# A change to a kernel

A Trainium2 kernel in raw Bass. Each change is traced through the code before it is run; then its result is given, and at the end why.

## The inputs

From the reference program:

~~~python
D_MODEL = 1024
BATCH = 1
SEQ = 512
DEPTH = 1
DEC_BATCH = 8
DEC_SEQ = 4
PAST_LEN = 2048
PAGE_SIZE = 128
HEAD_DIM = 64
NSA_HEADS = 8
NSA_KV_HEADS = 2
NSA_REP = NSA_HEADS // NSA_KV_HEADS
CMP_STRIDE = 16
CMP_BLOCK = 2 * CMP_STRIDE
CMP_HIDDEN = 2 * HEAD_DIM
SEL_BLOCK = 64
SEL_TOPN = 16
NSA_WINDOW = 512
NSA_QBLOCK = 64
DIL_HEADS = 4
DIL_CONFIGS = ((128, 1), (512, 4), (2048, 16))
N_DIL = 3
DIL_QBLOCK = 128
ROPE_THETA = 500000.0
ROPE_DIM = HEAD_DIM // 4
N_GROUPS = 4
EXPERTS_PER_GROUP = 8
N_EXPERTS = N_GROUPS * EXPERTS_PER_GROUP
EXPERT_TOPK = 2
EXPERT_FF = 256
MOE_BLOCK = 128
RMS_EPS = 1e-6
NSA_Q_DIM = NSA_HEADS * HEAD_DIM
NSA_KV_DIM = NSA_KV_HEADS * HEAD_DIM
DIL_DIM = DIL_HEADS * HEAD_DIM
SPLIT_POINTS = (NSA_Q_DIM,
                NSA_Q_DIM + 6 * NSA_KV_DIM,
                NSA_Q_DIM + 6 * NSA_KV_DIM + 3 * NSA_HEADS,
                NSA_Q_DIM + 6 * NSA_KV_DIM + 3 * NSA_HEADS + 3 * N_DIL * DIL_DIM)
~~~

The reference program's inputs, by name, type and shape:

~~~text
x_prompt: float32 [1, 512, 1024]
x_sample: float32 [8, 4, 1024]
cache_nsa_paged: float32 [1, 160, 128, 4, 2, 64]
cache_nsa_win: float32 [1, 8, 512, 2, 2, 64]
cache_dil_w128: float32 [1, 8, 128, 2, 4, 64]
cache_dil_w512: float32 [1, 8, 512, 2, 4, 64]
cache_dil_w2048: float32 [1, 8, 2048, 2, 4, 64]
page_table: int32 [8, 16]
norm_mix: float32 [1, 1024]
w_in: float32 [1, 1024, 5656]
cmp_pe_k: float32 [1, 32, 64]
cmp_w1_k: float32 [1, 2048, 128]
cmp_w2_k: float32 [1, 128, 64]
cmp_pe_v: float32 [1, 32, 64]
cmp_w1_v: float32 [1, 2048, 128]
cmp_w2_v: float32 [1, 128, 64]
w_branch_nsa: float32 [1, 512, 1024]
w_branch_dil: float32 [1, 256, 1024]
w_out: float32 [1, 1024, 1024]
norm_ffn: float32 [1, 1024]
router_grp_w: float32 [1, 1024, 4]
router_grp_b: float32 [1, 4]
router_exp_w: float32 [1, 1024, 32]
router_exp_b: float32 [1, 32]
expert_w_up: float32 [1, 32, 1024, 512]
expert_w_down: float32 [1, 32, 256, 1024]
norm_final: float32 [1024]
~~~

## The kernel

This version passes the check below. Parts that the changes do not touch are left out, as marked.

~~~python
import concourse.bass as bass
from concourse import mybir
from contextlib import ExitStack
import numpy as np
F32, I32, BF16 = mybir.dt.float32, mybir.dt.int32, mybir.dt.bfloat16
ALU, ACT, AX = mybir.AluOpType, mybir.ActivationFunctionType, mybir.AxisListType
P = 128
D = 1024
KD = D // P
TP, BS, SS = 512, 8, 4
TS = BS * SS
T = TP + TS
NT = TP // P
ROWS = [P] * NT + [TS]
HD, NH, KVH, REP = 64, 8, 2, 4
DH = 4
PAST, PAGE, NPAGE = 2048, 128, 16
STRIDE, CBLK = 16, 32
NCH = PAST // STRIDE
NCH_P = TP // STRIDE
QD, KVD, GD, DD = NH * HD, KVH * HD, 3 * NH, DH * HD
# ... lines 22 to 28 left out
HALF = 8
EPS = 1e-6
NEG = -1e30
FLOOR = -1e29
# ... lines 33 to 39 stand in the diff
MAXTURNS = -(-MAXBLK // PER_TURN)
MAXBLK = MAXTURNS * PER_TURN
MAXOVER = MAXBLK - NE
RING = 3
FIXED = NE // 2 - 2
SLOTS = MAXBLK * BLK
SCALE = HD ** -0.5
# ... lines 47 to 53 left out
    _c += _n
# ... lines 55 to 61 stand in the diff
def col_q(g):
# ... lines 63 to 65 left out
class Link:
    def __init__(self, eng, sem, base=None):
        self.eng, self.sem, self.base, self.n = eng, sem, base, 0
    def __call__(self, ins):
        self.n += 1
        ins.then_inc(self.sem, 1)
        if self.base is None:
            self.eng.wait_ge(self.sem, self.n)
        else:
            self.eng.wait_ge(self.sem, self.base + self.n + CREDIT)
# ... lines 76 to 86 left out
def bc(ap, axis, shape):
    return ap.unsqueeze(axis).to_broadcast(shape)
class Program:
    def __init__(self, nc, ins, consts, outs, ctx):
        self.nc, self.i, self.c, self.o, self.ctx = nc, ins, consts, outs, ctx
        self.uncredited = []
        self.used = []
    def sb(self, ctx, name, shape, dt=F32):
        return ctx.enter_context(self.nc.sbuf_tensor(name, shape, dt))
    def place_at(self, name, shape, dt=F32, skip=0):
        return self.nc.alloc_sbuf_tensor_at(name, shape, dt, offset=-(-self.nc.sbuf_base // 32) * 32 + skip)
    def parts_place(self, name, shape, skip=0):
        return self.place_at(name, shape, F32R, skip)
    def ps(self, ctx, name, shape):
        return ctx.enter_context(self.nc.psum_tensor(name, shape, F32))
    def sem(self, name):
        self.used.append(self.nc.alloc_semaphore(name=name))
        return self.used[-1]
# ... lines 105 to 109 left out
            def _(sp):
                sp.nop()
# ... lines 112 to 117 left out
            def _(sp):
                for s in self.uncredited:
                    sp.sem_inc(s, CREDIT)
        self.uncredited = []
    def norm_transpose(self, tag, xt, h, sq, gain, s_x, s_gain, hT, h_store=None, on_sync=None, on_pool=None,
                       s_ident=None, split=None):
# ... lines 124 to 163 left out
                def _(pool):
                    if on_pool is not None:
                        on_pool(pool)
# ... lines 167 to 272 left out
                def _(act):
                    with act.Fori(0, TURNS) as i:
                        for u in range(2):
                            copies(act, 0, act.copy, s_act, u, i)
                    copies(act, 0, act.copy, s_act, 0, TURNS)
                @block.gpsimd
                def _(pool):
                    self.bias_steps[0](pool)
# ... lines 281 to 331 left out
                    def put(dst, src):
                        self.n_rows_out += 1
                        sp.dma_start(dst, src).then_inc(self.s_rows_out, 16)
# ... lines 335 to 477 left out
        s_x = [self.sem(f"x_loaded{t}") for t in range(NT + 1)]
        s_id, s_gain, s_eps = self.sem("identity_loaded"), self.sem("gain_loaded"), self.sem("eps_and_zeros_ready")
# ... lines 480 to 485 left out
            def _(sp):
                for t in range(NT + 1):
                    sp.dma_start(rows[:ROWS[t], t, 0:D], self.x_src[t]).then_inc(s_x[t], 16)
            @block.scalar
            def _(act):
                act.dma_start(gain, self.i["norm_mix"][0].partition_broadcast(P)).then_inc(s_gain, 16)
                act.dma_start(self.ident[:, :], self.c["ident"]).then_inc(s_id, 16)
            @block.vector
            def _(dve):
                dve.memset(self.eps[:, :], EPS).then_inc(s_eps, 1)
                dve.memset(self.w2k[:, :, :], 0.0).then_inc(s_eps, 1)
# ... lines 497 to 555 left out
    def r(self, name):
        a, n = R_AT[name]
        return self.rs[:, a:a + n]
# ... lines 559 to 561 left out
    def compress_buffers(self, s, tag, n, tp, hp, kp, s_tp, s_ev, tp_per=8, ev_per=4):
# ... lines 563 to 565 left out
        b["s_h"] = [self.lsem(f"{tag}_hidden_summed{j}") for j in range(4)]
# ... lines 567 to 573 left out
        def transposes(kg):
            src_ready(kg)
            for half in range(2):
                pe.wait_ge(b["s_ev"][half], e0 + kg + CREDIT)
                for jj in range(4):
                    ins = pe.transpose(b["tp"][half][:, jj * n:(jj + 1) * n], src(kg, 4 * half + jj),
                                       self.ident[:n, :n])
                ins.then_inc(b["s_tp"], 1)
# ... lines 582 to 1077 left out
                def _(pe):
                    for c in range(C):
                        if c >= 2:
                            pe.wait_ge(s_ev, c - 1)
                        for t in range(NT):
                            ins = pe.transpose(tp[:, c % 2, t * P:(t + 1) * P], o_tok[:, t, c * P:(c + 1) * P], self.ident[:, :])
                        ins.then_inc(s_tp, 1)
                @block.vector
                def _(dve):
                    dve.wait_ge(self.s_pages, 8 * 16)
                    dve.tensor_scalar(ix[:, 1, :], ix[:, 0, :], float(PAGE // STRIDE), self.k("chunk_in_page"),
                                      ALU.mult, ALU.add).then_inc(s_ix, 1)
                    for c in range(C):
                        dve.wait_ge(s_tp, c + 1)
                        dve.tensor_copy(oT[:, c, 0:TP], tp[:, c % 2, :]).then_inc(s_ev, 1)
    def dilated_buffers(self):
        at = (self.nc.sbuf_top - 4 * 4 * SS * 2 * DD) // 32 * 32
# ... lines 1095 to 1124 left out
                def _(sp):
                    self.load_group1(sp, 0)
# ... lines 1127 to 1189 left out
                def _(pool):
                    pool.tensor_copy(self.vnew[:, 0:KVD], rows[:TS, t, C_VS:C_VS + KVD]).then_inc(s_vn, 1)
                    pool.tensor_copy(self.vnew[:, KVD:2 * KVD], rows[:TS, t, C_VW:C_VW + KVD]).then_inc(s_vn, 1)
                    for g in range(3):
                        c = col_q(g) + 2 * DD
                        pool.tensor_copy(self.vnew[:, 2 * KVD + g * DD:2 * KVD + (g + 1) * DD],
                                         rows[:TS, t, c:c + DD]).then_inc(s_vn, 1)
# ... lines 1197 to 1416 left out
    def sample_nsa(self, oT):
# ... lines 1418 to 1421 left out
        NB = PAST // 64
# ... lines 1423 to 1637 left out
                        link(dve.tensor_tensor(big[:, 1, :], big[:, 1, :], k("before"), ALU.mult))
# ... lines 1639 to 1672 left out
    def mix_places(self):
        at = -(-self.nc.sbuf_base // 32) * 32
        places = []
# ... lines 1676 to 1679 left out
    def load_w_up(self, sp, wu, slot, e):
        up = self.i["expert_w_up"][0]
        for u in range(2):
            sp.dma_start(wu[slot][:, u], up[bass.ds(e[u], 1)].rearrange("o (p k) f -> p (o k) f", p=P)).then_inc(self.s_wu[slot], 16)
    def load_w_down(self, sp, wd, slot, e):
# ... lines 1685 to 1700 stand in the diff
            s_r = [self.sem(f"mx_{name}_gated") for name in ("nsa", "dil")]
            s_v = self.sem("mx_mixed")
            s_wo = self.sem("mx_w_out_loaded")
            s_x = self.sem("mx_x_loaded")
# ... lines 1705 to 1715 stand in the diff
# ... lines 1716 to 1724 left out
                    sp.dma_start(wo[:, :, :], self.i["w_out"][0].rearrange("(k p) c -> p k c", p=P)).then_inc(s_wo, 16)
                    for t in range(NT + 1):
# ... lines 1727 to 1743 stand in the diff
                        if m % HK == 0:
                            pe.wait_ge(s_w[m // HK], 32)
                        for p, (c0, n) in enumerate(products):
                            if m >= 2:
                                pe.wait_ge(s_r[p], m - 1)
                            for half in range(2):
                                for k in range(n):
# ... lines 1751 to 1774 stand in the diff
                        if m > 0:
                            dve.wait_ge(s_v, m)
# ... lines 1777 to 1781 left out
# ... lines 1782 to 1800 stand in the diff
        gh = sb("g_onehot", [P, NTT, NG])
        ge = sb("group_logits", [P, NTT, NG, EPG])
        e8 = sb("e_logits", [P, NTT, EPG])
# ... lines 1804 to 1813 stand in the diff
        posn = sb("slot", [P, NTT, NE])
        over = sb("over", [P, NTT, NE])
        df = sb("dest_f", [P, 2, NTT])
        be = sb("block_expert_f", [1, MAXOVER, NE])
# ... lines 1818 to 1863 stand in the diff
                    act.activation(gx[:, :, :], gx[:, :, :], ACT.Exp).then_inc(s_e, 1)
                    act.wait_ge(s_sub, 2)
                    act.activation(sc[:, 5, :], sc[:, 5, :], ACT.Exp).then_inc(s_e, 1)
                @block.vector
                def _(dve):
                    link = Link(dve, s_d)
                    tt, ts, red = dve.tensor_tensor, dve.tensor_scalar, dve.tensor_reduce
                    def first_of_max(onehot, value, top, cand, order, n):
                        sh = [P, NTT, n]
                        link(red(top, value, AX.X, ALU.max))
                        link(tt(cand, value, bc(top, 2, sh), ALU.is_equal))
# ... lines 1875 to 1883 stand in the diff
                    link(tt(ge[:, :, :, :], lg[:, :, NG:L].rearrange("p t (g e) -> p t g e", g=NG),
# ... lines 1885 to 1887 left out
                    link(dve.scalar_tensor_tensor(e8[:, :, :], eh[:, 0], NEG, e8[:, :, :], ALU.mult, ALU.add))
# ... lines 1889 to 1900 stand in the diff
                    link(tt(sc[:, 4, :], sc[:, 4, :], sc[:, 3, :], ALU.mult))
                    link(dve.reciprocal(wt[:, 0, :], sc[:, 4, :]))
# ... lines 1903 to 1911 stand in the diff
                    link(red(st[:, :], sq[:, :, :], AX.X, ALU.add))
                    tt(en[:, :], st[:, :], nb[:, :], ALU.add)
                    link(dve.scalar_tensor_tensor(fs[:, :], st[:, :], float(BLK), r("over_slot"), ALU.mult, ALU.add))
                    link(tt(over[:, :, :], over[:, :, :], bc(fs[:, :], 1, [P, NTT, NE]), ALU.mult))
                    link(tt(posn[:, :, :], posn[:, :, :], over[:, :, :], ALU.add))
# ... lines 1917 to 1923 stand in the diff
                    link(tt(tf[:, :], r("block_no")[0:1, 0:MAXOVER:PER_TURN], en[0:1, NE - 1:NE].to_broadcast([1, MAXOVER // PER_TURN]), ALU.is_lt))
                    link(red(tn[:, :], tf[:, :], AX.X, ALU.add))
                    link(ts(tn[:, :], tn[:, :], 1.0, None, ALU.add))
# ... lines 1927 to 1949 stand in the diff
            tp = self.ps(s, "ex_tp", [P, 2, 512])
# ... lines 1951 to 1961 stand in the diff
# ... lines 1962 to 1968 left out
            s_y = [self.sem(f"ex_y_stored{q}") for q in range(2)]
# ... lines 1970 to 1976 left out
            with nc.Block() as block:
# ... lines 1978 to 2005 left out
                def _(pool):
# ... lines 2007 to 2012 left out
                    def scatter(pair, rows):
# ... lines 2014 to 2018 left out
                        pool.indirect_dma_start(self.y_d, bass.IndirectOffsetOnAxis(ap=rows, axis=0), ys[:, q, :], None,
                                                bounds_check=2 * T - 1, oob_is_err=False).then_inc(s_y[q], 16)
                    def gather_counted(pair):
# ... lines 2022 to 2024 left out
                        pool.tensor_copy(ix[:, q, :], table[:, bass.ds(p, 1), :].rearrange("p o x -> p (o x)")).then_inc(s_ix, 1)
# ... lines 2026 to 2028 left out
                    def scatter_counted(pair):
                        p, q, k, slot, use = pair
                        pool.wait_ge(s_y[q], 16 * k + 16)
                        pool.nop(nofuse=True)
                        pool.tensor_copy(iy[:, q, :], table[:, bass.ds(p, 1), :].rearrange("p o x -> p (o x)")).then_inc(s_iy, 1)
                        pool.wait_ge(s_iy, p - FIXED + 3 + CREDIT)
# ... lines 2035 to 2048 stand in the diff
                            gather(fixed(p + 4), table[:, p + 4, 0:1])
# ... lines 2050 to 2055 left out
                    for q in range(2):
                        pool.wait_ge(s_y[q], 16 * m + 16 * (FIXED // 2) + 16)
# ... lines 2058 to 2158 left out
                def _(dve):
                    def gate(pair):
                        p, q, k, slot, use = pair
                        dve.wait_ge(s_sl, p + 1 + CREDIT)
                        dve.tensor_tensor(ac[:, q, :], sl[:, q, :], up_ps[:, q, FF:2 * FF], ALU.mult).then_inc(s_ac, 1)
                    def copy_h(pair):
                        p, q, k, slot, use = pair
                        dve.wait_ge(s_t0, p + 1 + CREDIT)
                        dve.tensor_copy(hT[:, q, 0:4, :], half_h[0]).then_inc(s_hd, 1)
                    def copy_y(pair):
                        p, q, k, slot, use = pair
# ... lines 2170 to 2176 stand in the diff
                        if p + 1 < FIXED:
# ... lines 2178 to 2190 left out
    def finish(self, x2, wt):
# ... lines 2192 to 2194 left out
        with ExitStack() as s:
            yg = self.sb(s, "fi_y", [P, NT + 1, 2, D])
            gain = self.sb(s, "fi_gain", [P, D])
            sq = self.sb(s, "fi_sq", [P, D])
            ms = self.sb(s, "fi_ms", [P, 2, NT + 1])
# ... lines 2200 to 2207 left out
                    def norm(t):
                        n = ROWS[t]
                        dve.wait_ge(s_r, t + 1)
                        link(dve.reciprocal(ms[:n, 1, t:t + 1], ms[:n, 0, t:t + 1]))
                        dve.scalar_tensor_tensor(x2[:n, t, :], x2[:n, t, :], ms[:n, 1, t:t + 1], gain[:n, :],
                                                 ALU.mult, ALU.mult).then_inc(s_o, 1)
# ... lines 2214 to 2258 left out
    def put(name, parts):
        a, n = MASK_AT[name]
        masks[:, a:a + n] = np.concatenate(parts, 1)
# ... lines 2262 to 2271 left out
    def put(name, a):
        c, n = K_AT[name]
        out[:a.shape[0], c:c + n] = a.reshape(a.shape[0], n)
# ... lines 2275 to 2282 left out
    tok_d = seq * SS + step_d
    put("row_tok", tok[:, None] == np.arange(16)[None])
    put("row_tok_d", (tok_d[:, None] == np.arange(16)[None]) & used[:, None])
    tt = np.arange(TS)[:, None, None]
# ... lines 2287 to 2306 left out
def route_constants():
    out = np.zeros((P, R_WIDTH), np.float32)
    def put(name, a):
        c, n = R_AT[name]
        out[:, c:c + n] = a
    r = np.arange(P)[:, None]
    put("g_order", NG - np.arange(NG)[None])
# ... lines 2314 to 2320 stand in the diff
    put("e_no", np.arange(NE)[None])
# ... lines 2322 to 2325 left out
def decoder_layer(nc, ins, consts, outs):
    with ExitStack() as ctx:
        p = Program(nc, ins, consts, outs, ctx)
# ... lines 2329 to 2335 stand in the diff
        p.n_rows_out = 0
        p.ident = p.sb(ctx, "ident", [P, P])
        p.eps = p.sb(ctx, "eps", [P, 1])
# ... lines 2339 to 2346 stand in the diff
        sample_place = p.sb(sample, "sample_place", [P, max(2 * KD * WCH, K_WIDTH + 4 * P + 8 * TS + 4 * KVD + 3 * DD)])
        at = 0
# ... lines 2349 to 2373 left out
        QR = (NT + 1) * QD
        w_upper = p.parts_place("w_in_upper", [P, 2, KD, WCH])
        p.merge_w_upper = p.parts_place("merge_w_upper", [P, MERGE_RING, KD, P], skip=4 * QR)
        place = p.sb(rows_life, "qrot_and_o_tok", [P, QR + NT * (QD + DD)])
# ... lines 2378 to 2381 left out
        with ExitStack() as source:
            pc_src = p.sb(source, "prompt_cmp_source", [NCH_P, 4, STRIDE, HD])
            hT = p.sb(source, "hT_upper", [P, KD, T], F32R)
            with ExitStack() as s:
# ... lines 2386 to 2388 left out
                s_w, s_x, s_gain, beside, tables_loaded = p.first_loads(rows, gain, w)
                split = (hT_rest, lambda t: rows[:, t, 0:KD * ROWS[t]].rearrange("p (k r) -> p k r", k=KD))
                p.norm_transpose("mix", rows[:, :, 0:D], rows[:, :, D:2 * D], rows[:, 2, 2 * D:3 * D], gain,
                                 s_x, s_gain, hT, split=split, **beside)
# ... lines 2393 to 2405 left out
        sample.close()
# ... lines 2407 to 2438 stand in the diff
    ("nsa_rows_prompt", (1, 1, TP, 4, KVH, HD)), ("nsa_rows_sample", (1, BS, SS, 4, KVH, HD)),
# ... lines 2440 to 2452 left out
    arrays, ins, consts, outs = {}, {}, {}, {}
# ... lines 2454 to 2456 left out
        ins[name] = nc.dram_tensor(f"in_{name}", a.shape, mybir.dt.from_np(a.dtype), kind="ExternalInput").ap()
# ... lines 2458 to 2466 left out
~~~

## The check

Each version is built for the chip and then run in the instruction-level simulator with its race detector on. The run must end, and the outputs must be finite and agree with the reference within bounds. A version can fail by a data race, a semaphore race, a deadlock, NaN or inf, wrong values, a read of memory that it has not written, or a refusal by the build. The simulator fills memory that was never written with NaN and refuses most reads of bytes that still belong to an earlier tile.

## Change 1, to the kernel above

~~~diff
--- before.py
+++ after.py
@@ -33,7 +33,7 @@
 NG, EPG, NE, FF = 4, 8, 32, 256
 BLK = 64
 PER_TURN = 4
-NOBODY = 1 << 20
+NOBODY = 1 << 12
 MAXOVER = (2 * T - 1) // BLK
 MAXBLK = NE + MAXOVER
 MINTURNS = NE // PER_TURN
@@ -55,7 +55,8 @@
 K_WIDTH = _c
 R_AT, _c = {}, 0
 for _name, _n in (("g_order", NG), ("e_order", EPG), ("is_token", NT + 1), ("token_id", 4 * (NT + 1)), ("ones", P), ("earlier", P),
-                  ("e_before", NE * NE), ("block_no", MAXOVER), ("e_no", NE), ("e_slot", NE), ("over_slot", NE)):
+                  ("e_before", NE * NE), ("block_no", MAXOVER), ("e_no", NE), ("e_slot", NE), ("over_slot", NE),
+                  ("limits", 8), ("block_from", MAXBLK + 1), ("place", BLK)):
     R_AT[_name] = (_c, _n)
     _c += _n
 R_WIDTH = _c
@@ -1685,16 +1686,21 @@
         down = self.i["expert_w_down"][0]
         for u in range(2):
             sp.dma_start(wd[slot][:, u], down[bass.ds(e[u], 1)].rearrange("o (p c) f -> p (o c) f", p=P)).then_inc(self.s_wd[slot], 16)
-    def mix(self, oT, x2, gain, places, wu, wd):
+    def mix(self, oT, x2, gain, places, wu, wd, h2T, h2, sq, lg):
         nc = self.nc
         HT = T // 2
         HK = KD // 2
+        QT = D // 4
+        L = NG + NE
+        LAST = 2 * NT
         products = [(0, 4), (4, 2)]
         with ExitStack() as s:
             w, sg, pr = places
             mixT = self.sb(s, "mx_mixT", [P, KD, T])
             wo = self.sb(s, "mx_w_out", [P, KD, D])
+            ms = self.sb(s, "ffn_ms", [P, 2, NT + 1])
             ps = self.ps(s, "mx_ps", [P, 8, 512])
+            logits = ps[:, 3, 0:(NT + 1) * L].rearrange("p (t l) -> p t l", l=L)
             s_w = [self.sem(f"mx_branch_w_loaded{h}") for h in range(2)]
             s_g = [self.sem(f"mx_gates_loaded{h}") for h in range(2)]
             s_p = [self.sem(f"mx_{name}_summed") for name in ("nsa", "dil")]
@@ -1705,11 +1711,20 @@
             s_mt = self.sem("mx_residual_summed")
             s_xr = self.sem("mx_x2_ready")
             s_gain = self.sem("ffn_gain_loaded")
-            self.s_router = self.sem("router_inputs_loaded")
-            s_z = self.sem("no_token_ready")
-            self.s_zs = self.sem("slots_cleared")
+            s_router = self.sem("router_inputs_loaded")
+            s_sq, s_rms = self.sem("ffn_squares_summed"), self.sem("ffn_rms_ready")
+            s_h, s_st = self.sem("ffn_h_ready"), self.sem("ffn_h_stored")
+            s_tp = self.sem("ffn_transposed")
+            s_ev = [self.sem("ffn_hT_by_dve"), self.sem("ffn_hT_by_act")]
+            s_pad = self.sem("ffn_hT_padded")
+            s_l = self.sem("rt_logits_summed")
+            s_dve = self.sem("ffn_dve_chain")
+            self.s_hz = self.sem("ex_h_zeroed")
+            self.s_rb = self.sem("rt_ones_and_earlier_cast")
             self.s_wu = [self.sem(f"ex_w_up_loaded{pair}") for pair in range(RING)]
             self.s_wd = [self.sem(f"ex_w_down_loaded{pair}") for pair in range(RING)]
+            def turned(t, half):
+                return ps[:, 4 + 2 * (t % 2) + half, :].rearrange("p (a r) -> p a r", a=4)
             with nc.Block() as block:
                 @block.sync
                 def _(sp):
@@ -1727,17 +1742,24 @@
                         sp.dma_start(x2[:ROWS[t], t, :], self.x_src[t]).then_inc(s_x, 16)
                     sp.dma_start(gain[:, :], self.i["norm_ffn"][0].partition_broadcast(P)).then_inc(s_gain, 16)
                     wr, bias = self.wr, self.router_bias
-                    sp.dma_start(wr[:, :, 0:NG], self.i["router_grp_w"][0].rearrange("(k p) g -> p k g", p=P)).then_inc(self.s_router, 16)
-                    sp.dma_start(wr[:, :, NG:NG + NE], self.i["router_exp_w"][0].rearrange("(k p) g -> p k g", p=P)).then_inc(self.s_router, 16)
-                    sp.dma_start(bias[:, 0:NG], self.i["router_grp_b"][0].partition_broadcast(P)).then_inc(self.s_router, 16)
-                    sp.dma_start(bias[:, NG:NG + NE], self.i["router_exp_b"][0].partition_broadcast(P)).then_inc(self.s_router, 16)
-                    sp.dma_start(self.rs[:, :], self.c["route"]).then_inc(self.s_router, 16)
-                    sp.wait_ge(s_z, 1)
-                    sp.dma_start(self.tok_d.rearrange("(p c) o -> p (c o)", p=P), self.no_token[:, :]).then_inc(self.s_zs, 16)
+                    sp.dma_start(wr[:, :, 0:NG], self.i["router_grp_w"][0].rearrange("(k p) g -> p k g", p=P)).then_inc(s_router, 16)
+                    sp.dma_start(wr[:, :, NG:NG + NE], self.i["router_exp_w"][0].rearrange("(k p) g -> p k g", p=P)).then_inc(s_router, 16)
+                    sp.dma_start(bias[:, 0:NG], self.i["router_grp_b"][0].partition_broadcast(P)).then_inc(s_router, 16)
+                    sp.dma_start(bias[:, NG:NG + NE], self.i["router_exp_b"][0].partition_broadcast(P)).then_inc(s_router, 16)
+                    sp.dma_start(self.rs[:, :], self.c["route"]).then_inc(s_router, 16)
                     sp.wait_ge(s_v, KD)
-                    for pair in range(2):
-                        self.load_w_up(sp, wu, pair, (2 * pair, 2 * pair + 1))
-                        self.load_w_down(sp, wd, pair, (2 * pair, 2 * pair + 1))
+                    self.load_w_up(sp, wu, 0, (0, 1))
+                    self.load_w_down(sp, wd, 0, (0, 1))
+                    for t in range(NT + 1):
+                        sp.wait_ge(s_h, t + 1)
+                        sp.dma_start(self.h2_d[t * P:t * P + ROWS[t], :], h2[:ROWS[t], t % 3, :]).then_inc(s_st, 16)
+                    sp.wait_ge(s_st, 16 * (NT + 1))
+                    sp.wait_ge(s_mt, LAST + 1)
+                    self.load_w_up(sp, wu, 2, (4, 5))
+                    self.load_w_down(sp, wd, 2, (4, 5))
+                    sp.wait_ge(s_l, 1)
+                    self.load_w_up(sp, wu, 1, (2, 3))
+                    self.load_w_down(sp, wd, 1, (2, 3))
                 @block.tensor
                 def _(pe):
                     for m in range(KD):
@@ -1751,24 +1773,89 @@
                                     ins = pe.matmul(ps[:, 4 * (m % 2) + 2 * p + half, 0:HT], w[:, c0 + k, m * P:(m + 1) * P],
                                                     oT[:, c0 + k, half * HT:(half + 1) * HT], start=k == 0, stop=k == n - 1)
                             ins.then_inc(s_p[p], 1)
+                    def residual(n):
+                        t, half = divmod(n, 2)
+                        if n >= 3:
+                            pe.wait_ge(s_xr, n - 2)
+                        for k in range(KD):
+                            if n == 0:
+                                pe.wait_ge(s_v, k + 1)
+                            if n < LAST:
+                                ins = pe.matmul(ps[:, n % 3, :], mixT[:, k, t * P:(t + 1) * P],
+                                                wo[:, k, half * 512:(half + 1) * 512], start=k == 0, stop=k == KD - 1)
+                                continue
+                            for j in range(4):
+                                ins = pe.matmul(ps[32 * j:32 * j + 32, n % 3, 0:QT], mixT[:, k, TP:T],
+                                                wo[:, k, j * QT:(j + 1) * QT], start=k == 0, stop=k == KD - 1)
+                        ins.then_inc(s_mt, 1)
+                    def transposes(t):
+                        n = ROWS[t]
+                        pe.wait_ge(s_h, t + 1)
+                        if t >= 2:
+                            pe.wait_ge(s_ev[0], t - 1)
+                            pe.wait_ge(s_ev[1], t - 1)
+                        for k in range(KD):
+                            ins = pe.transpose(turned(t, k // 4)[:, k % 4, :n], h2[:n, t % 3, k * P:(k + 1) * P], self.ident[:n, :n])
+                            if k % 4 == 3:
+                                ins.then_inc(s_tp, 1)
+                    def router(t):
+                        pe.wait_ge(s_ev[0], t + 1)
+                        pe.wait_ge(s_ev[1], t + 1)
+                        for k in range(KD):
+                            ins = pe.matmul(logits[:, t, :], h2T[:, k, t * P:(t + 1) * P], self.wr[:, k, :], start=k == 0, stop=k == KD - 1)
+                        return ins
                     pe.wait_ge(s_wo, 16)
                     pe.wait_ge(s_r[0], KD)
                     pe.wait_ge(s_r[1], KD)
-                    for n in range(2 * (NT + 1)):
-                        t, half = divmod(n, 2)
-                        if n >= 8:
-                            pe.wait_ge(s_xr, n - 7)
-                        for k in range(KD):
-                            if n == 0:
-                                pe.wait_ge(s_v, k + 1)
-                            ins = pe.matmul(ps[:ROWS[t], n % 8, :], mixT[:, k, t * P:t * P + ROWS[t]],
-                                            wo[:, k, half * 512:(half + 1) * 512], start=k == 0, stop=k == KD - 1)
-                        ins.then_inc(s_mt, 1)
+                    for t in range(NT):
+                        residual(2 * t)
+                        if t > 0:
+                            transposes(t - 1)
+                        residual(2 * t + 1)
+                        if t == 1:
+                            pe.wait_ge(s_router, 80)
+                        if t > 0:
+                            router(t - 1)
+                    residual(LAST)
+                    transposes(NT - 1)
+                    router(NT - 1)
+                    transposes(NT)
+                    pe.wait_ge(s_pad, 1)
+                    router(NT).then_inc(s_l, 1)
                 @block.gpsimd
                 def _(pool):
-                    pool.memset(self.no_token[:, :], NOBODY).then_inc(s_z, 1)
+                    pool.wait_ge(s_v, KD)
+                    pool.memset(h2T[:, :, T:(NT + 1) * P], 0.0).then_inc(s_pad, 1)
+                    pool.memset(self.ex_h[:, :, :], 0.0).then_inc(self.s_hz, 1)
+                    pool.wait_ge(s_router, 80)
+                    pool.tensor_copy(self.ones_earlier[:, :], self.rs[:, R_AT["ones"][0]:R_AT["ones"][0] + 2 * P]).then_inc(self.s_rb, 1)
+                @block.scalar
+                def _(act):
+                    def rms(t):
+                        n = ROWS[t]
+                        act.wait_ge(s_xr, min(2 * t + 2, LAST + 1))
+                        if t == 0:
+                            act.wait_ge(s_v, KD)
+                        else:
+                            act.wait_ge(s_sq, t)
+                        act.activation(sq[:n, :], x2[:n, t, :], ACT.Square, accum_out=ms[:n, 0, t:t + 1]).then_inc(s_sq, 1)
+                        act.wait_ge(s_sq, t + 1)
+                        act.activation(ms[:n, 0, t:t + 1], ms[:n, 0, t:t + 1], ACT.Sqrt, bias=self.eps[:n, :],
+                                       scale=1.0 / D).then_inc(s_rms, 1)
+                    def copy_hT(t):
+                        n = ROWS[t]
+                        act.wait_ge(s_tp, 2 * t + 2)
+                        act.copy(h2T[:, 4:8, t * P:t * P + n], turned(t, 1)[:, :, :n]).then_inc(s_ev[1], 1)
+                    rms(0)
+                    for t in range(1, NT):
+                        copy_hT(t - 1)
+                        rms(t)
+                    rms(NT)
+                    copy_hT(NT - 1)
+                    copy_hT(NT)
                 @block.vector
                 def _(dve):
+                    link = Link(dve, s_dve)
                     for m in range(KD):
                         if m % HK == 0:
                             dve.wait_ge(s_g[m // HK], 32)
@@ -1782,19 +1869,51 @@
                         for p in range(2):
                             dve.wait_ge(s_r[p], m + 1)
                         dve.tensor_tensor(mixT[:, m, :], pr[:, 0, :], pr[:, 1, :], ALU.add).then_inc(s_v, 1)
-                    dve.wait_ge(s_x, 16 * (NT + 1))
-                    for n in range(2 * (NT + 1)):
+                    def add(n):
                         t, half = divmod(n, 2)
                         dve.wait_ge(s_mt, n + 1)
-                        part = x2[:ROWS[t], t, half * 512:(half + 1) * 512]
-                        dve.tensor_tensor(part, ps[:ROWS[t], n % 8, :], part, ALU.add).then_inc(s_xr, 1)
-            return s_gain
-    def route_tiles(self, s):
+                        if n < LAST:
+                            part = x2[:, t, half * 512:(half + 1) * 512]
+                            dve.tensor_tensor(part, ps[:, n % 3, :], part, ALU.add).then_inc(s_xr, 1)
+                            return
+                        for j in range(4):
+                            part = x2[:TS, t, j * QT:(j + 1) * QT]
+                            ins = dve.tensor_tensor(part, ps[32 * j:32 * j + 32, n % 3, 0:QT], part, ALU.add)
+                        ins.then_inc(s_xr, 1)
+                    def norm(t):
+                        n = ROWS[t]
+                        dve.wait_ge(s_rms, t + 1)
+                        link(dve.reciprocal(ms[:n, 1, t:t + 1], ms[:n, 0, t:t + 1]))
+                        if t >= 3:
+                            dve.wait_ge(s_st, 16 * (t - 2))
+                        dve.scalar_tensor_tensor(h2[:n, t % 3, :], x2[:n, t, :], ms[:n, 1, t:t + 1], gain[:n, :],
+                                                 ALU.mult, ALU.mult).then_inc(s_h, 1)
+                    def copy_hT(t):
+                        n = ROWS[t]
+                        dve.wait_ge(s_tp, 2 * t + 1)
+                        dve.tensor_copy(h2T[:, 0:4, t * P:t * P + n], turned(t, 0)[:, :, :n]).then_inc(s_ev[0], 1)
+                    dve.wait_ge(s_x, 16 * (NT + 1))
+                    dve.wait_ge(s_gain, 16)
+                    for t in range(NT):
+                        add(2 * t)
+                        if t > 0:
+                            copy_hT(t - 1)
+                        add(2 * t + 1)
+                        if t == 0:
+                            dve.wait_ge(s_v, KD)
+                        norm(t)
+                    add(LAST)
+                    copy_hT(NT - 1)
+                    norm(NT)
+                    copy_hT(NT)
+                    dve.wait_ge(s_router, 80)
+                    dve.wait_ge(s_l, 1)
+                    dve.tensor_tensor(lg[:, :, :], logits, bc(self.router_bias[:, :], 1, [P, NT + 1, L]), ALU.add)
+    def route_tiles(self, s, lg):
         NTT = NT + 1
         L = NG + NE
         def sb(name, shape, dt=F32):
             return self.sb(s, "rt_" + name, shape, dt)
-        lg = sb("logits", [P, NTT, L])
         gx = sb("g_exp", [P, NTT, NG])
         sc = sb("scalars", [P, 8, NTT])
         gc = sb("g_cand", [P, NTT, NG])
@@ -1804,10 +1923,16 @@
         ec = sb("e_cand", [P, NTT, EPG])
         eh = sb("e_onehot", [P, 2, NTT, EPG])
         oh = sb("onehot", [P, 2, NTT, NE])
-        both = sb("both", [P, NTT, NE])
+        both = sb("both", [P, NTT, NE], BF16)
         cnt = sb("count", [P, NE])
         nb = sb("blocks", [P, NE])
         sq = sb("before", [P, NE, NE])
+        lm = sb("limits_passed", [P, NE, 8])
+        ge2 = sb("slot_reaches_block", [P, 2 * NTT, MAXBLK + 1])
+        bo = sb("block_onehot", [P, 2 * NTT, MAXBLK])
+        bn = sb("block_of_slot", [P, 2 * NTT])
+        po = sb("place_onehot", [P, 2 * NTT, BLK])
+        wid = sb("ids_by_block", [P, 2 * NTT, 2, MAXBLK])
         st = sb("start", [P, NE])
         fs = sb("over_from", [P, NE])
         en = sb("end", [P, NE])
@@ -1818,46 +1943,43 @@
         bf = sb("block_expert_s", [1, MAXOVER])
         tf = sb("turns_f", [1, MAXOVER // PER_TURN])
         tn = sb("turns_n", [1, 1])
-        return lg, gx, sc, gc, gh, ge, e8, ec, eh, oh, both, cnt, nb, sq, st, fs, en, posn, over, df, be, bf, tf, tn
-    def route(self, tiles, h2T, wt, dest, blk, turns, wu, wd):
+        return lg, gx, sc, gc, gh, ge, e8, ec, eh, oh, both, cnt, nb, sq, lm, ge2, bo, bn, po, wid, st, fs, en, posn, over, df, be, bf, tf, tn
+    def route(self, tiles, wt, blk, turns):
         nc = self.nc
         r = self.r
         NTT = NT + 1
         L = NG + NE
         with ExitStack() as s:
             wr, bias = self.wr, self.router_bias
-            lg, gx, sc, gc, gh, ge, e8, ec, eh, oh, both, cnt, nb, sq, st, fs, en, posn, over, df, be, bf, tf, tn = tiles
-            ids = self.token_ids
-            ps = self.ps(s, "rt_logits_ps", [P, NTT, L])
+            lg, gx, sc, gc, gh, ge, e8, ec, eh, oh, both, cnt, nb, sq, lm, ge2, bo, bn, po, wid, st, fs, en, posn, over, df, be, bf, tf, tn = tiles
             pp = self.ps(s, "rt_pos_ps", [P, NTT + 1, NE])
-            s_l = self.sem("rt_logits_summed")
+            tb = self.ps(s, "rt_table_ps", [P, 2, MAXBLK // 2])
             s_d = self.sem("rt_dve_chain")
             s_sub = self.sem("rt_differences_ready")
             s_e = self.sem("rt_exp_done")
             s_oh = self.sem("rt_onehots_ready")
             s_pp = self.sem("rt_positions_summed")
-            s_ds = self.sem("rt_slots_ready")
-            self.s_sc = self.sem("tokens_scattered")
+            s_id = self.sem("rt_ids_placed")
+            s_tb = self.sem("rt_table_summed")
+            self.s_tab = self.sem("token_table_ready")
+            ones, earlier = self.ones_earlier[:, 0:P], self.ones_earlier[:, P:2 * P]
             with nc.Block() as block:
-                @block.sync
-                def _(sp):
-                    sp.wait_ge(s_l, 1)
-                    self.load_w_up(sp, wu, 2, (4, 5))
-                    self.load_w_down(sp, wd, 2, (4, 5))
                 @block.tensor
                 def _(pe):
-                    pe.wait_ge(self.s_router, 80)
-                    for t in range(NTT):
-                        for k in range(KD):
-                            ins = pe.matmul(ps[:, t, :], h2T[:, k, t * P:(t + 1) * P], wr[:, k, :], start=k == 0, stop=k == KD - 1)
-                    ins.then_inc(s_l, 1)
+                    pe.wait_ge(self.s_rb, 1)
                     pe.wait_ge(s_oh, 1)
                     for t in range(NTT + 1):
                         for u in range(min(t, NTT)):
-                            ins = pe.matmul(pp[:, t, :], r("ones"), both[:, u, :], start=u == 0, stop=t == NTT and u == NTT - 1)
+                            ins = pe.matmul(pp[:, t, :], ones, both[:, u, :], start=u == 0, stop=t == NTT and u == NTT - 1)
                         if t < NTT:
-                            ins = pe.matmul(pp[:, t, :], r("earlier"), both[:, t, :], start=t == 0, stop=True)
+                            ins = pe.matmul(pp[:, t, :], earlier, both[:, t, :], start=t == 0, stop=True)
                     ins.then_inc(s_pp, 1)
+                    pe.wait_ge(s_id, 1)
+                    for n in range(2 * NTT):
+                        for u in range(2):
+                            ins = pe.matmul(tb[u * BLK:(u + 1) * BLK, :, :], po[:, n, :], wid[:, n, :, u:MAXBLK:2],
+                                            start=n == 0, stop=n == 2 * NTT - 1)
+                    ins.then_inc(s_tb, 1)
                 @block.scalar
                 def _(act):
                     act.wait_ge(s_sub, 1)
@@ -1875,9 +1997,6 @@
                         link(tt(cand, cand, bc(order, 1, sh), ALU.mult))
                         link(red(sc[:, 7, :], cand, AX.X, ALU.max))
                         link(tt(onehot, cand, bc(sc[:, 7, :], 2, sh), ALU.is_equal))
-                    dve.tensor_copy(ids[:, :, :, :].rearrange("p t j x -> p (t j x)"), r("token_id")).then_inc(s_ds, 1)
-                    dve.wait_ge(s_l, 1)
-                    link(tt(lg[:, :, :], ps[:, :, :], bc(bias[:, :], 1, [P, NTT, L]), ALU.add))
                     g = lg[:, :, 0:NG]
                     first_of_max(gh[:, :, :], g, sc[:, 0, :], gc[:, :, :], r("g_order"), NG)
                     tt(gx[:, :, :], g, bc(sc[:, 0, :], 2, [P, NTT, NG]), ALU.subtract).then_inc(s_sub, 1)
@@ -1889,12 +2008,11 @@
                     first_of_max(eh[:, 1], e8[:, :, :], sc[:, 2, :], ec[:, :, :], r("e_order"), EPG)
                     tt(sc[:, 5, :], sc[:, 2, :], sc[:, 1, :], ALU.subtract).then_inc(s_sub, 1)
                     for j in range(2):
-                        for t in range(NTT):
-                            ins = tt(oh[:, j, t, :].rearrange("p (g e) -> p g e", g=NG), bc(gh[:, t, :], 2, [P, NG, EPG]),
-                                     bc(eh[:, j, t, :], 1, [P, NG, EPG]), ALU.mult)
+                        ins = tt(oh[:, j].rearrange("p t (g e) -> p t g e", g=NG), bc(gh[:, :, :], 3, [P, NTT, NG, EPG]),
+                                 bc(eh[:, j], 2, [P, NTT, NG, EPG]), ALU.mult)
                     link(ins)
-                    link(tt(both[:, :, :], oh[:, 0], oh[:, 1], ALU.add))
-                    tt(both[:, :, :], both[:, :, :], bc(r("is_token"), 2, [P, NTT, NE]), ALU.mult).then_inc(s_oh, 1)
+                    link(tt(posn[:, :, :], oh[:, 0], oh[:, 1], ALU.add))
+                    tt(both[:, :, :], posn[:, :, :], bc(r("is_token"), 2, [P, NTT, NE]), ALU.mult).then_inc(s_oh, 1)
                     dve.wait_ge(s_e, 2)
                     link(red(sc[:, 3, :], gx[:, :, :], AX.X, ALU.add))
                     link(ts(sc[:, 4, :], sc[:, 5, :], 1.0, None, ALU.add))
@@ -1903,9 +2021,8 @@
                     link(tt(wt[:, 1, :], wt[:, 0, :], sc[:, 5, :], ALU.mult))
                     dve.wait_ge(s_pp, 1)
                     link(dve.tensor_copy(cnt[:, :], pp[:, NTT, :]))
-                    link(ts(nb[:, :], cnt[:, :], BLK + 0.5, None, ALU.is_gt))
-                    for j in range(2, -(-T // BLK)):
-                        link(dve.scalar_tensor_tensor(nb[:, :], cnt[:, :], j * BLK + 0.5, nb[:, :], ALU.is_gt, ALU.add))
+                    link(tt(lm[:, :, :], bc(cnt[:, :], 2, [P, NE, 8]), bc(r("limits"), 1, [P, NE, 8]), ALU.is_gt))
+                    link(red(nb[:, :], lm[:, :, :], AX.X, ALU.add))
                     tt(posn[:, :, :], pp[:, 0:NTT, :], bc(r("e_slot"), 1, [P, NTT, NE]), ALU.add)
                     ts(over[:, :, :], pp[:, 0:NTT, :], BLK - 0.5, None, ALU.is_gt)
                     link(tt(sq[:, :, :], bc(nb[:, :], 1, [P, NE, NE]), r("e_before").rearrange("p (e f) -> p e f", e=NE), ALU.mult))
@@ -1917,7 +2034,18 @@
                     for j in range(2):
                         link(tt(oh[:, j], oh[:, j], posn[:, :, :], ALU.mult))
                         link(red(df[:, j, :], oh[:, j], AX.X, ALU.add))
-                    dve.tensor_copy(dest[:, :, :], df[:, :, :]).then_inc(s_ds, 1)
+                    slots = df[:, :, :].rearrange("p j t -> p (j t)")
+                    N2 = 2 * NTT
+                    link(tt(ge2[:, :, :], bc(slots, 2, [P, N2, MAXBLK + 1]), bc(r("block_from"), 1, [P, N2, MAXBLK + 1]), ALU.is_ge))
+                    tt(bo[:, :, :], ge2[:, :, 0:MAXBLK], ge2[:, :, 1:MAXBLK + 1], ALU.subtract)
+                    link(red(bn[:, :], ge2[:, :, 1:MAXBLK + 1], AX.X, ALU.add))
+                    link(dve.scalar_tensor_tensor(bn[:, :], bn[:, :], -float(BLK), slots, ALU.mult, ALU.add))
+                    tt(po[:, :, :], bc(bn[:, :], 2, [P, N2, BLK]), bc(r("place"), 1, [P, N2, BLK]), ALU.is_equal)
+                    ids = r("token_id").rearrange("p (t j x) -> p t j x", t=NTT, j=2)
+                    for j in range(2):
+                        half = slice(j * NTT, (j + 1) * NTT)
+                        ins = tt(wid[:, half], bc(bo[:, half], 2, [P, NTT, 2, MAXBLK]), bc(ids[:, :, j, :], 3, [P, NTT, 2, MAXBLK]), ALU.mult)
+                    ins.then_inc(s_id, 1)
                     link(tt(be[:, :, :], bc(en[0:1, :], 1, [1, MAXOVER, NE]), bc(r("block_no")[0:1, :], 2, [1, MAXOVER, NE]), ALU.is_le))
                     link(red(bf[:, :], be[:, :, :], AX.X, ALU.add))
                     link(ts(bf[:, :], bf[:, :], float(NE - 1), None, ALU.min))
@@ -1927,23 +2055,17 @@
                     dve.tensor_copy(blk[:, 0:NE], r("e_no")[0:1, :])
                     dve.tensor_copy(blk[:, NE:MAXBLK], bf[:, :])
                     dve.tensor_copy(turns[:, :], tn[:, :])
-                @block.gpsimd
-                def _(pool):
-                    pool.wait_ge(s_ds, 2)
-                    pool.wait_ge(self.s_zs, 16)
-                    for t in range(NT + 1):
-                        for j in range(2):
-                            pool.indirect_dma_start(self.tok_d, bass.IndirectOffsetOnAxis(ap=dest[:ROWS[t], j, t:t + 1], axis=0),
-                                                    self.token_ids[:ROWS[t], t, j, :], None).then_inc(self.s_sc, 16)
-    def experts(self, wu, wd, hT, aT, blk, turns):
+                    dve.wait_ge(s_tb, 1)
+                    ts(self.table[:, :, :].rearrange("p n x -> p x n"), tb[:, :, :], float(NOBODY), None, ALU.add).then_inc(self.s_tab, 1)
+    def experts(self, wu, wd, aT, blk, turns):
         nc = self.nc
         B = BLK
         sides = [slice(u * B, (u + 1) * B) for u in range(2)]
         with ExitStack() as s:
-            table = self.sb(s, "ex_token_table", [P, MAXBLK // 2, 2], I32)
+            hT = self.sb(s, "ex_hT", [P, 2, KD, P])
+            table, hg = self.table, self.ex_h
             ix = self.sb(s, "ex_tokens", [P, 2, 2], I32)
             iy = self.sb(s, "ex_places", [P, 2, 2], I32)
-            hg = self.sb(s, "ex_h", [P, 2, D])
             sl = self.sb(s, "ex_silu", [P, 2, FF])
             ac = self.sb(s, "ex_act", [P, 2, FF])
             ys = self.sb(s, "ex_y", [P, 2, D])
@@ -1951,11 +2073,9 @@
             up_ps = self.ps(s, "ex_up_ps", [P, 2, 512])
             tq = self.ps(s, "ex_tq", [P, 512])
             dn_ps = self.ps(s, "ex_down_ps", [P, 2, 512])
-            s_tab = self.sem("ex_token_table_loaded")
             s_ix = self.lsem("ex_tokens_copied")
             s_iy = self.lsem("ex_places_copied")
             s_hg = [self.sem(f"ex_h_gathered{q}") for q in range(2)]
-            s_hz = self.sem("ex_h_zeroed")
             s_t0 = self.lsem("ex_h_half_transposed")
             s_th = [self.lsem(f"ex_h_transposed{q}") for q in range(2)]
             s_hd, s_ha = self.lsem("ex_hT_by_dve"), self.lsem("ex_hT_by_act")
@@ -2035,14 +2155,12 @@
                         pool.nop(nofuse=True)
                         scatter(pair, iy[:, q, 1:2])
                     m = last_turns(pool)
-                    pool.wait_ge(self.s_sc, 2 * (NT + 1) * 16)
-                    pool.wait_ge(s_hz, 1)
-                    pool.dma_start(table[:, :, :], self.tok_d.rearrange("(n p) o -> p n o", p=P)).then_inc(s_tab, 16)
-                    pool.wait_ge(s_tab, 16)
+                    pool.wait_ge(self.s_hz, 1)
+                    pool.wait_ge(self.s_tab, 1)
                     for p in range(4):
                         gather(fixed(p), table[:, p, 0:1])
                     for q in range(2):
-                        pool.dma_start(iy[:, q, :], self.tok_d[P * q:P * q + P, :]).then_inc(s_y[q], 16)
+                        pool.dma_start(iy[:, q, :], self.c["route"][:, 0:2].bitcast(I32)).then_inc(s_y[q], 16)
                     for p in range(FIXED - 2):
                         scatter(fixed(p), table[:, p, 1:2])
                         if p + 4 < FIXED:
@@ -2170,7 +2288,6 @@
                         dve.wait_ge(s_dn[slot], use + CREDIT)
                         dve.wait_ge(s_y[q], 16 * k + 16)
                         dve.tensor_copy(ys[:, q, 512:D], dn_ps[:, 1, :]).then_inc(s_yd, 1)
-                    dve.memset(hg[:, :, :], 0.0).then_inc(s_hz, 1)
                     copy_h(fixed(0))
                     for p in range(FIXED):
                         gate(fixed(p))
@@ -2314,7 +2431,11 @@
     put("e_order", EPG - np.arange(EPG)[None])
     put("is_token", r + P * np.arange(NT + 1)[None] < T)
     token = r + P * np.arange(NT + 1)[None]
-    put("token_id", np.stack([token, 2 * token, token, 2 * token + 1], 2).reshape(P, -1))
+    ids = np.stack([token, 2 * token, token, 2 * token + 1], 2) - NOBODY
+    put("token_id", np.where(token[:, :, None] < T, ids, 0).reshape(P, -1))
+    put("limits", BLK * (np.arange(8)[None] + 1) + 0.5)
+    put("block_from", BLK * np.arange(MAXBLK + 1)[None])
+    put("place", np.arange(BLK)[None])
     put("ones", 1)
     put("earlier", r < np.arange(P)[None])
     put("e_before", (np.arange(NE)[None, :] < np.arange(NE)[:, None]).reshape(1, -1))
@@ -2329,7 +2450,6 @@
         p.merge_d = nc.dram_tensor("merge_gates_scratch", (2 * KD, P, T), F32).ap()
         p.h2_d = nc.dram_tensor("h2_scratch", (T, D), F32).ap()
         p.y_d = nc.dram_tensor("y_scratch", (2 * T, D), F32).ap()
-        p.tok_d = nc.dram_tensor("token_scratch", (SLOTS, 2), I32).ap()
         p.s_moved = nc.alloc_semaphore(name="caches_moved")
         p.n_moved = 4 * BS
         p.s_rows_out = p.sem("rows_stored")
@@ -2339,8 +2459,8 @@
         p.ones = p.sb(ctx, "ones", [P, 1])
         p.merge_w_rest = p.parts_place("merge_w_rest", [P, MERGE_RING, KD, P])
         p.merge_w = p.place_at("merge_w", [P, MERGE_RING, KD, P])
-        ex_hT = p.place_at("ex_hT", [P, 2, KD, P])
-        ex_aT = p.place_at("ex_actT", [P, 2, 2, P], skip=4 * 2 * KD * P)
+        p.ex_h = p.place_at("ex_h", [P, 2, D])
+        ex_aT = p.place_at("ex_actT", [P, 2, 2, P], skip=4 * 2 * D)
         oT = p.sb(ctx, "oT", [P, (QD + DD) // P, T])
         sample = ctx.enter_context(ExitStack())
         hT_rest = p.parts_place("hT_rest", [P, KD, T])
@@ -2407,32 +2527,31 @@
         p.clear_semaphores()
         x2 = p.sb(ctx, "x2", [P, NT + 1, D])
         wt = p.sb(ctx, "expert_weight", [P, 2, NT + 1])
-        dest = p.sb(ctx, "slot_of_token", [P, 2, NT + 1], I32)
         blk = p.sb(ctx, "block_expert", [1, MAXBLK], I32)
         turns = p.sb(ctx, "counted_turns", [1, 1], I32)
-        p.token_ids = p.sb(ctx, "token_ids", [P, NT + 1, 2, 2], I32)
+        p.table = p.sb(ctx, "token_table", [P, MAXBLK // 2, 2], I32)
+        p.ones_earlier = p.sb(ctx, "ones_and_earlier", [P, 2 * P], BF16)
         mixing = p.mix_places()
-        wu = [p.sb(ctx, f"ex_w_up{j}", [P, 2, KD, 2 * FF]) for j in range(2)]
-        wd = [p.sb(ctx, f"ex_w_down{j}", [P, 2, 2, D]) for j in range(2)]
+        wu, wd = [p.sb(ctx, "ex_w_up0", [P, 2, KD, 2 * FF])], [p.sb(ctx, "ex_w_down0", [P, 2, 2, D])]
+        h2T = p.place_at("h2T", [P, KD, (NT + 1) * P])
+        h2 = p.place_at("h2", [P, 3, D], skip=4 * KD * (NT + 1) * P)
+        squares = p.place_at("ffn_squares", [P, D], skip=4 * (KD * (NT + 1) * P + 3 * D))
+        wu.append(p.sb(ctx, "ex_w_up1", [P, 2, KD, 2 * FF]))
+        wd.append(p.sb(ctx, "ex_w_down1", [P, 2, 2, D]))
         with ExitStack() as s:
             p.rs = p.sb(s, "route_constants", [P, R_WIDTH])
             p.wr = p.sb(s, "router_w", [P, KD, NG + NE])
             p.router_bias = p.sb(s, "router_bias", [P, NG + NE])
-            p.no_token = p.sb(s, "no_token", [P, 2 * SLOTS // P], I32)
             gain = p.sb(s, "gain_ffn", [P, D])
-            s_gain = p.mix(oT, x2, gain, mixing, wu, wd)
-            tiles = p.route_tiles(s)
-            last = 4 * (2 * KD * 2 * FF + 2 * 2 * D)
-            at = (nc.sbuf_top - last) // 32 * 32
+            up, down = 4 * 2 * KD * 2 * FF, 4 * 2 * 2 * D
+            at = (nc.sbuf_top - up - down) // 32 * 32
             wu.append(nc.alloc_sbuf_tensor_at("ex_w_up2", [P, 2, KD, 2 * FF], F32, offset=at))
-            wd.append(nc.alloc_sbuf_tensor_at("ex_w_down2", [P, 2, 2, D], F32, offset=at + 4 * 2 * KD * 2 * FF))
-            h2T = p.sb(s, "h2T", [P, KD, (NT + 1) * P])
-            h2 = p.sb(s, "h2", [P, NT + 1, D])
-            squares = p.sb(s, "ffn_squares", [P, D])
-            p.norm_transpose("ffn", x2, h2, squares, gain, None, s_gain, h2T, h_store=p.h2_d,
-                             on_pool=lambda pool: pool.memset(h2T[:, :, T:(NT + 1) * P], 0.0))
-            p.route(tiles, h2T, wt, dest, blk, turns, wu, wd)
-        p.experts(wu, wd, ex_hT, ex_aT, blk, turns)
+            wd.append(nc.alloc_sbuf_tensor_at("ex_w_down2", [P, 2, 2, D], F32, offset=at + up))
+            lg = p.sb(s, "rt_logits", [P, NT + 1, NG + NE])
+            p.mix(oT, x2, gain, mixing, wu, wd, h2T, h2, squares, lg)
+            tiles = p.route_tiles(s, lg)
+            p.route(tiles, wt, blk, turns)
+        p.experts(wu, wd, ex_aT, blk, turns)
         p.finish(x2, wt)
 OUTS = [
     ("y_prompt", (1, TP, D)), ("y_sample", (BS, SS, D)),
~~~

### Trace

1. The diff, hunk by hunk.
 - `NOBODY` becomes 4096. `R_AT` gains `limits`, `block_from` and `place`.
 - `mix` takes `h2T, h2, squares, lg`. It absorbs norm, transposes and router; PSUM banks are residual 0 to 2, logits 3, transposes 4 to 7. New semaphores include `s_h`, `s_st`, `s_tp`, `s_ev`, `s_pad`, `s_l`, `s_hz`, `s_rb`. Loads of ring slot 2 and then 1 move here.
 - `route_tiles` gains `lm, ge2, bo, bn, po, wid`; `both` becomes BF16.
 - `route` builds the table by matmul in `tb`; the scatter to `tok_d` goes.
 - `experts` uses `self.table` and `self.ex_h`, waits on `s_hz` and `s_tab`, and fills `iy` from `c["route"]`.
 - The top level overlays `h2T`, `h2`, `ffn_squares` on slot 1's bytes, puts `ex_h` over `oT`, and puts slot 2 at `sbuf_top - up - down`.

2. Constants. MAXOVER = 1087 // 64 = 16 and MAXBLK = 48. The old block count used thresholds 64.5 and j = 2..8, eight in all; `limits` gives 64.5..512.5, also eight. `block_from` has 49 entries, so block 47 is `ge2[47] - ge2[48]`. The largest place is 1087, below 4096, and 4096 exceeds `2 * T - 1`. These agree.

3. Table. Does `tb` equal the old memory table? Slot 130 has bn = 2 and place 2; u = 0 and column 1 pick block 2, so the value lands at partition 2, pair 1. The old view `(n p)` puts 130 at n = 1, p = 2. An empty slot gives 0 + 4096, and a full one token - 4096 + 4096. Padding rows have id 0. The two halves write partitions 0 to 63 and 64 to 127, different quadrants, so their `start` flags do not clear each other under the Trainium skill's PSUM rule. The DVE writes `po` before the instruction that increments `s_id`, which PE awaits. Finding: the table is right.

4. PSUM in `mix`. Residual(0) waits for both `s_r` at 8, so every product bank has been read. Residual(3) reuses bank 0 after `s_xr >= 1`; residual(8) reuses bank 2 after `s_xr >= 6`, that is add(5). Its four groups lie in four quadrants of bank 2, 32 rows each. `logits` in bank 3 holds 180 columns; each router group finishes before the next starts, and DVE reads only after `s_l`. Transposes(2) write banks 4 and 5 after both `s_ev` reach 1. No bank is shared by two engines unordered.

5. Semaphore order and deadlock. PE transposes(0) come after residual(2) and need norm(0), which needs add(0), add(1) and rms(0), all of residuals 0 and 1. DVE then does add(2), copy_hT(0), add(3), and PE residual(3) needs only `s_xr >= 1`. For the last tile, rms(4) waits `min(10, 9)` = 9, which add(8) supplies. norm(3) waits `s_st >= 16`. Could a different DMA supply that 16? The stores share `s_st`, but sp issues store 1 after `s_h >= 2` with store 0 possibly in flight, so `s_st >= 16` could mix increments of both. `h2` slot 0 is rewritten by norm(3) after that wait. Transposes(0), also a reader of that slot, finished by then because copy_hT(0) waited `s_tp`, while ACT's half is behind rms(1), which precedes rms(3). That leaves store 0 with store 1's partial increments as a possible weakness; the kernel's simulator treatment of shared counts is not printed.

6. `ex_h` over `oT`: 8192 + 2048 bytes against 6 * 544 * 4 = 13056. The memset waits `s_v >= 8`, after all products that read `oT`. `h2T` 20480, `h2` 12288 and squares 4096 total 36864, inside slot 1's 49152. The slot 1 load waits `s_l`, after the last router read, with `s_st >= 80` covering `h2`. Both are closed.

7. Slot 2 inside `mix`. It is loaded after `s_mt >= 9`, so `mixT` and `wo` are dead. `ms` sits behind them; its last reader is norm(4), covered by `s_st >= 80`. That closes `mix` itself.

8. Slot 2 against `route`. Formerly this load started inside route after `s_l`, with tiles first and `h2T` after them. Now it flies while `rt_` tiles, allocated after `lg` from the same base, are in use. Do they meet? Bytes per partition, rounded to 32. Persistent: ident 512, eps and ones 64, oT 13056, x2 20480, wt 64, blk 192, turns 32, table 192, ones_earlier 512, and slots 0 and 1 98304. Sum 133408.

9. Then `rs`: R_WIDTH = 4+8+5+20+128+128+1024+16+32+32+32+8+49+64 = 1550, so 6208; `wr` 1152, bias 160, gain 4096, `lg` 736. Running sum 145760.

10. Tiles: gx to gh with sc 448, ge 640, e8 and ec 320, eh 320, oh 1280, both 320, cnt and nb 256, sq 4096, lm 1024, ge2 1984, bo 1920, bn 64, po 2560, wid 3840, st, fs and en 384, posn and over 1280, df 64, be 2048, small ones 128. Sum 22976, so the end is at 168736. Items in left-out lines could only raise it.

11. Slot 2 needs 32768 + 16384 = 49152. The Trainium skill gives about 208 KiB, 212992 bytes, usable per partition after the descriptor scratch. It then starts at 163840 from the same origin. The tail of `wid` (160992 to 164832) and `st`, `fs`, `en`, `posn`, `over`, `df`, `be` and the small ones lie inside it, an overlap of 4896 bytes. The old tiles ended near 156300 and stayed clear.

12. Is anything ordering them? Route's DVE waits on `s_e`, `s_pp` and `s_tb`, never on `s_wu[2]`; the load is issued on sp before its completion matters. DVE writes `posn` with the DMA into the same bytes unordered, and the tiles would also damage expert weights. No printed line closes this. The exact `sbuf_top` is not printed, and a top 16 KiB higher would clear it.

13. Weighing. Table arithmetic, banks and the cross-engine order hold. The overlap of slot 2's DMA with route tiles would be met on every schedule, and the shared `s_st` count is a lesser doubt. The forecast is a data race in SBUF during `route`, conditional on the usable size.

Verdict before the run: it fails with a data race (chance of passing: 42 in 100).

### Result

The version failed with a semaphore race.

~~~text
SemaphoreRace: DVE (I-7768) waits for semaphore $119 ffn_h_stored >= 16, which can be met by SP (I-7268) (incremented it to 16) and also by SP (I-7272) (incremented it to 48): on hardware the wait may pass after either.
~~~

## Trying a fix

Step 5 left this open: `s_st` is one count for all stores. The wait of `norm(3)` for `ffn_h_stored >= 16` means store 0 (I-7268, to 16), but a later store in flight (I-7272, to 48) can also meet it. The repair gives each of the three `h2` slots its own count.

~~~diff
--- before.py
+++ after.py
@@ -1714,5 +1714,5 @@
             s_router = self.sem("router_inputs_loaded")
             s_sq, s_rms = self.sem("ffn_squares_summed"), self.sem("ffn_rms_ready")
-            s_h, s_st = self.sem("ffn_h_ready"), self.sem("ffn_h_stored")
+            s_h, s_st = self.sem("ffn_h_ready"), [self.sem(f"ffn_h_stored{q}") for q in range(3)]
             s_tp = self.sem("ffn_transposed")
             s_ev = [self.sem("ffn_hT_by_dve"), self.sem("ffn_hT_by_act")]
@@ -1753,6 +1753,7 @@
                     for t in range(NT + 1):
                         sp.wait_ge(s_h, t + 1)
-                        sp.dma_start(self.h2_d[t * P:t * P + ROWS[t], :], h2[:ROWS[t], t % 3, :]).then_inc(s_st, 16)
-                    sp.wait_ge(s_st, 16 * (NT + 1))
+                        sp.dma_start(self.h2_d[t * P:t * P + ROWS[t], :], h2[:ROWS[t], t % 3, :]).then_inc(s_st[t % 3], 16)
+                    for q in range(3):
+                        sp.wait_ge(s_st[q], 16 * len(range(q, NT + 1, 3)))
                     sp.wait_ge(s_mt, LAST + 1)
                     self.load_w_up(sp, wu, 2, (4, 5))
@@ -1886,5 +1887,5 @@
                         link(dve.reciprocal(ms[:n, 1, t:t + 1], ms[:n, 0, t:t + 1]))
                         if t >= 3:
-                            dve.wait_ge(s_st, 16 * (t - 2))
+                            dve.wait_ge(s_st[t % 3], 16 * (t // 3))
                         dve.scalar_tensor_tensor(h2[:n, t % 3, :], x2[:n, t, :], ms[:n, 1, t:t + 1], gain[:n, :],
                                                  ALU.mult, ALU.mult).then_inc(s_h, 1)
~~~

Stores 3 and 4 reuse counts 0 and 1 only after `s_h` reaches 4 and 5, so they follow the waits of `norm(3)` and `norm(4)`. The last waits are 32, 32 and 16, five stores in all. Two more semaphores are a small risk. The larger one is step 11: if the usable top is 212992, slot 2's load meets the route tiles, a fault that the first one may have hidden. Chance of passing: 52 in 100.

The patched version failed with a data race.

~~~text
RaceCondition: Single-core race (core 0)
WRITE(rt_slot) without proper synchronization with prior op WRITE(ex_w_up2_7237) that updates ex_w_up_loaded2 to 16, but this WRITE only waited on ex_w_up_loaded2 >= 0 since its last clear or decrement (32 increments before that are not counted). The prior op is SDMA packets on HWDGE queue of SP (qSPDynamicHW) engines 0,1,2,3,4,5,6,7,8,9,10,11,12,13,14,15 (#184 on engine 0).
Prior Instruction I-7281 :  SP DMACopy wait:S[mx_residual_summed]>=9 out=[dt.float32@ex_w_up2_7237_set:[[8192, 128], [1, 4096]]] in=[dt.float32@in_expert_w_up_set+2097152:[[4096, 128], [1, 4096]]] queue=qSPDynamicHW mode=Copy oob_is_err=True cce_op=AluOpType.bypass single_packet=False ant_dge_precooked=True  update:S[ex_w_up_loaded2]+=16
[cut]
~~~

### A second try, on top of the first

The first fault is gone; the run now reaches the fault that it hid, the one of steps 8 to 11. The DVE writes `rt_slot`, which is `posn`, without waiting for the load of `ex_w_up2` that adds to `ex_w_up_loaded2`. SP issues that load (I-7281) inside `mix`, after `mx_residual_summed >= 9`; the message is cut after it. By the trace's recount the tiles run from 145760 to 168736, and slot 2 likely begins at 163840. Change 1 set this off with larger tiles and an earlier load. The route tiles must end below slot 2. `router_w`, `router_bias` and `gain` are dead once `mix` ends, so an inner scope gives their 5408 bytes back. `ge2` and `be` can lie in `sq`, dead after `st` is summed: 4032 more.

~~~diff
--- before.py
+++ after.py
@@ -1930,5 +1930,5 @@
         sq = sb("before", [P, NE, NE])
         lm = sb("limits_passed", [P, NE, 8])
-        ge2 = sb("slot_reaches_block", [P, 2 * NTT, MAXBLK + 1])
+        ge2 = sq[:, :, :].rearrange("p e f -> p (e f)")[:, 0:2 * NTT * (MAXBLK + 1)].rearrange("p (n b) -> p n b", n=2 * NTT)
         bo = sb("block_onehot", [P, 2 * NTT, MAXBLK])
         bn = sb("block_of_slot", [P, 2 * NTT])
@@ -1941,5 +1941,5 @@
         over = sb("over", [P, NTT, NE])
         df = sb("dest_f", [P, 2, NTT])
-        be = sb("block_expert_f", [1, MAXOVER, NE])
+        be = sq[0:1, 0:MAXOVER, :]
         bf = sb("block_expert_s", [1, MAXOVER])
         tf = sb("turns_f", [1, MAXOVER // PER_TURN])
@@ -2542,13 +2542,14 @@
         with ExitStack() as s:
             p.rs = p.sb(s, "route_constants", [P, R_WIDTH])
-            p.wr = p.sb(s, "router_w", [P, KD, NG + NE])
-            p.router_bias = p.sb(s, "router_bias", [P, NG + NE])
-            gain = p.sb(s, "gain_ffn", [P, D])
+            lg = p.sb(s, "rt_logits", [P, NT + 1, NG + NE])
             up, down = 4 * 2 * KD * 2 * FF, 4 * 2 * 2 * D
             at = (nc.sbuf_top - up - down) // 32 * 32
             wu.append(nc.alloc_sbuf_tensor_at("ex_w_up2", [P, 2, KD, 2 * FF], F32, offset=at))
             wd.append(nc.alloc_sbuf_tensor_at("ex_w_down2", [P, 2, 2, D], F32, offset=at + up))
-            lg = p.sb(s, "rt_logits", [P, NT + 1, NG + NE])
-            p.mix(oT, x2, gain, mixing, wu, wd, h2T, h2, squares, lg)
+            with ExitStack() as before_route:
+                p.wr = p.sb(before_route, "router_w", [P, KD, NG + NE])
+                p.router_bias = p.sb(before_route, "router_bias", [P, NG + NE])
+                gain = p.sb(before_route, "gain_ffn", [P, D])
+                p.mix(oT, x2, gain, mixing, wu, wd, h2T, h2, squares, lg)
             tiles = p.route_tiles(s, lg)
             p.route(tiles, wt, blk, turns)
~~~

The tiles now take 18944 bytes from 140352 and end at 159296, which is 4544 below 163840. The DVE has waited for the loads of the reused bytes and, through `s_l`, for the last router matmul. Inside `sq`, `ge2` follows the linked sum into `st`, and `be` follows the linked sum into `bn`. Left-out allocations could use up the margin, and a later fault in `experts` may still be hidden. Chance of passing: 77 in 100.

The patched version passed the check.

The run bears out the overlap that the load of slot 2 had with the route tiles, and both cures together pass the check; the patched version was not run on a chip. It cures both faults and keeps the early load. No run tested the scope and the two views apart: by the recount, the scope alone ends the tiles at 163328, 512 below slot 2. In `route`, `wr, bias = self.wr, self.router_bias` now names freed tiles, and no printed line of `route` uses them. These addresses assume a top of 212992, which is not printed. The second try named the earlier load beside the larger tiles, but the larger tiles alone bring the overlap: before change 1 the load was issued in `route` after `s_l`, and no printed line ordered it against the DVE's later tile writes there either.

## Why change 1 failed

For a wait for at least a count of DMAs' increments, one that it did not count is safe only when ordered after the wait or after the increments that it counted. For the wait of `norm(3)`, stores 1 and 2 are ordered after neither; stores 3 and 4 come after the wait. The Trainium skill's "DMA: Bandwidth & Descriptors" gives the reason: up to 16 engines each post +1, and a second DMA in flight on one semaphore can fill the count before the first has landed. Before change 1, `h2` had `NT + 1` slots, so none was reused.

On a chip `norm(3)` could overwrite rows that store 0 has not read, putting wrong rows in `h2_scratch` (not run).

The second fault has its own rule: a DMA and an engine that write the same bytes need an order between them, and the DMA's full completion count shows that its data has landed. `alloc_sbuf_tensor_at` takes a given offset, and tiles allocated later in the scope can reach it. Before the change, `h2T` and later tiles lay there, and the load waited for the last router matmul; the route tiles ended below slot 2. Making the DVE wait for the load would not alone have mended this, since a tile written after the load has landed damages the weights that `experts` is to use.

The trace in hindsight. Step 5 reached the first fault but left it as "a possible weakness", and step 13 called it "a lesser doubt". The check's own text lists a semaphore race among the failures. Step 13's statement that "the cross-engine order" holds was therefore false for this wait. Step 5 also named only store 1 as the rival, while store 2 can be in flight too. Its phrase that ACT's half "is behind rms(1)" is false as well: `copy_hT(0)` stands before `rms(1)` on ACT.

Steps 8 to 11 found the second fault, and the run after the first repair bore it out, though `sbuf_top` was assumed. Step 13 forecast the right kind of failure for it, but the semaphore race in `mix` came first and ended the first run. The old tiles' end recounts nearer 156832 than 156300, still clear of slot 2. Step 1 says that the loads of slots 2 and 1 move into `mix`, which is false for slot 1: its load was already there and only comes later.

To carry over. When a wait for at least a count guards the reuse of a buffer, list every DMA that adds to that semaphore and that the wait does not count. Unless each is ordered after the wait or after the increments counted, the count does not prove the counted DMAs complete. When a load into a fixed offset moves earlier, or the tiles below it grow, add up every tile that is in use between the issue of the load and the last use of its data.
